# A change to a kernel

A Trainium2 kernel in Tile. Each change is traced through the code before it is run; then its result is given, and at the end why.

## The inputs

From the reference program:

~~~python
D_MODEL = 1024
BATCH = 1
SEQ = 256
DEPTH = 2
N_A = DEPTH // 2
N_B = DEPTH - N_A
MEM_LEN = 256
MEM_HEADS = 4
MEM_DH = D_MODEL // (2 * MEM_HEADS)
MEM_WIDTH = MEM_HEADS * MEM_DH
GLA_HEADS = 4
GLA_DV = D_MODEL // (2 * GLA_HEADS)
GLA_DK = GLA_DV // 2
GLA_QK = GLA_HEADS * GLA_DK
GLA_V = GLA_HEADS * GLA_DV
GLA_RANK = 16
GLA_TAU = 16.0
GLA_CHUNK = 64
NSA_HEADS = 8
NSA_GROUPS = 2
NSA_HPG = NSA_HEADS // NSA_GROUPS
NSA_DH = D_MODEL // (2 * NSA_HEADS)
NSA_WIDTH = NSA_HEADS * NSA_DH
KV_WIDTH = NSA_GROUPS * NSA_DH
CMP_BLOCK = 32
CMP_STRIDE = 16
CMP_HIDDEN = 256
SEL_BLOCK = 64
SEL_TOPN = 16
WINDOW = 512
Q_BLOCK = 128
FFN_DIM = ((8 * D_MODEL // 3 + 127) // 128) * 128
CONV_WIDTH = 3
EPS = 1e-6
A_PROJ = 2 * GLA_QK + 2 * GLA_V + GLA_RANK + MEM_WIDTH
B_PROJ = NSA_WIDTH + 3 * NSA_HEADS + MEM_WIDTH
SHARED_KV_PROJ = 6 * KV_WIDTH
F32 = jnp.float32
DEPTH_2 = 1
CHUNK = 64
N_META = 16
D_MIX = D_MODEL
D_ATTN = D_MIX // 2
HEAD_DIM = 64
D_POOL = D_MIX - D_ATTN
def setup_inputs(seed=0):
    out = dict(first_inputs(seed))
    for name, value in second_inputs(seed + 1).items():
        if name != "x":
            out[name + "_2"] = value
    return out
def setup_inputs(seed=0):
    import zlib
    import numpy as np
    out = dict(_drawn_inputs(seed))
    spreads = {}
    factors = {'g_mem': 8.0,
     'conv_b': 7.468,
     'a_b_alpha': 8.0,
     'a_g_head': 5.127,
     'g_kv': 8.0,
     'pe_k': 8.0,
     'pe_v': 2.681,
     'q_norm_w_2': 6.156,
     'k_norm_w_2': 8.0}
    for name, (base, spread) in spreads.items():
        noise = np.random.default_rng([zlib.crc32(name.encode()), seed]).standard_normal(out[name].shape)
        drawn = base * np.exp(spread * noise) if base else spread * noise
        out[name] = __import__('jax').numpy.asarray(drawn.astype(out[name].dtype))
    for name, factor in factors.items():
        out[name] = (out[name] * factor).astype(out[name].dtype)
    return out
~~~

## The kernel

This version passes the check below. Parts that the changes do not touch are left out, as marked.

~~~python
import numpy as np
import concourse.bass as bass
import concourse.tile as tile
from concourse import mybir
FT = mybir.dt.float32
FR = mybir.dt.float32r
I32 = mybir.dt.int32
U8 = mybir.dt.uint8
AF = mybir.ActivationFunctionType
OP = mybir.AluOpType
AX = mybir.AxisListType
PSUM = bass.MemoryType.PSUM
D, T, KD, META, LT, FF, NF = 1024, 256, 8, 16, 272, 2816, 22
# ... lines 14 to 23 stand in the diff
    return _blk(name, l, [(c0, 128)])
def _half(name, l, c0):
    return [_blk(name, l, [(c0, 512)])]
def _down(name, l, m):
# ... lines 28 to 31 left out
FGC = _blk("w_in_2", 0, [(1536, 8), (-1, 24)])
def _bq(j):
    return _blk("b_w_in", 0, [(64 * j, 64), (64 * (4 + j), 64)])
VSW = _blk("w_kv", None, [(3 * 128, 128), (5 * 128, 128)])
def _consts():
    c = {}
# ... lines 38 to 44 stand in the diff
        j, t = i[:, None], i[None, :]
        same = j // (2 * s) == t // (2 * s)
        second = (t % (2 * s)) >= s
        mid = (t // (2 * s)) * 2 * s + s
        lv.append((same & np.where(second, (j >= mid) & (j <= t), (j > t) & (j < mid))).astype(np.float32))
        mk.append((same & (j < mid)).astype(np.float32)[:, np.flatnonzero(second[0])])
    mk.append(np.eye(128, dtype=np.float32))
    c["mlev"] = np.concatenate(lv, 1)
    c["mpre"] = (i[:, None] <= i[None, :]).astype(np.float32)
    c["gmask"] = np.concatenate(mk, 1)
    t, s = i[:, None] + 128, np.arange(256)[None, :]
    c["dist"] = np.where(t >= s, t - s, 3.0e38).astype(np.float32)
    bc = []
    for tt in range(2):
        t = i[:, None, None, None] + 128 * tt
        j, g, n = np.arange(4)[None, :, None, None], np.arange(2)[None, None, :, None], np.arange(16)[None, None, None, :]
        d = t - (16 * n + 31)
        slope = 2.0 ** -(4.0 * g + j + 1.0)
        bc.append(np.where((d >= 0) & (n < 15), -slope * d, NEG).astype(np.float32).reshape(128, 128))
    c["distc"] = np.concatenate(bc, 1)
    c["hmask"] = (i[:, None] // 16 == np.arange(8)[None, :]).astype(np.float32)
    r = np.zeros((128, 128), np.float32)
# ... lines 67 to 70 left out
    c["four"] = (i[:, None] % 32 == np.arange(32)[None, :]).astype(np.float32)
    r = np.zeros((128, 128), np.float32)
    r[:16] = np.tile(np.eye(16, dtype=np.float32), (1, 8))
# ... lines 74 to 79 left out
for _k, _v in CONST.items():
    COFF[_k] = (_o, _v.shape[1])
    _o += _v.shape[1]
NCONST = _o
VOFF, _o = {}, 0
for _k, _n in (("g_mix0", 8), ("g_mix1", 8), ("g_ffn0", 8), ("g_ffn1", 8), ("g_mem0", 8), ("g_mem1", 8), ("g_kv", 8),
               ("g_final", 8), ("norm1", 8), ("norm2", 8), ("conv_w0", 66), ("conv_w1", 66), ("conv_b0", 22),
               ("conv_b1", 22), ("g_head", 1), ("qn", 1), ("kn", 1), ("pool_scale", 4), ("b_fg", 1), ("pe_k", 16),
# ... lines 88 to 91 left out
class Ev:
    def __init__(self):
        self.t = None
class Slots:
    def __init__(self, tiles):
        self.free = [(0.0, i, t) for i, t in enumerate(tiles)]
# ... lines 98 to 104 stand in the diff
LNEXP, EXPTANH, SILU = "natural_log_exp_and_others", "exp_and_others", "silu_and_others"
TABLES = {"Exp": (LNEXP, EXPTANH), "Ln": (LNEXP,), "Silu": (SILU,), "Tanh": (EXPTANH,)}
LOAD, TICK = 1.3, 3.4
HOP = {"P": 0.2, "V": 0.13, "S": 0.17, "G": 0.17, "D": 0.1}
class Sched:
    def __init__(self, nc):
        self.nc, self.exp_set = nc, LNEXP
        self.at = dict.fromkeys("PVSGD", 0.0)
        self.threads, self.now, self.hop, self.n, self.table, self.busy = [], 0.0, 0.0, 0, None, {}
    def spawn(self, gen, prio=5):
        th = Thread(gen, prio, self.now + self.hop, self.n)
        self.n += 1
        self.threads.append(th)
        self.threads.sort(key=lambda x: (x.prio, x.n))
        self._advance(th, None)
        return th.done
    def set(self, ev):
        ev.t = self.now + self.hop
    def give(self, slots, tile):
        slots.free.append((self.now + self.hop, self.n, tile))
        self.n += 1
    def _advance(self, th, value):
        keep = self.now, self.hop
# ... lines 128 to 135 stand in the diff
            self.threads.remove(th)
        self.now, self.hop = keep
    def _settle(self):
        moved = True
        while moved:
            moved = False
            for th in list(self.threads):
                it = th.item
                if it is None or isinstance(it, Op):
                    continue
                if isinstance(it, Slots):
                    if it.free:
                        best = min(it.free, key=lambda f: f[:2])
                        it.free.remove(best)
                        if best[0] > th.t:
                            th.t, th.eng = best[0], None
                        self._advance(th, best[2])
                        moved = True
                    continue
                evs = [it] if isinstance(it, Ev) else it
                if all(e.t is not None for e in evs):
                    last = max([e.t for e in evs], default=0.0)
                    if last > th.t:
                        th.t, th.eng = last, None
                    self._advance(th, None)
                    moved = True
    def tables(self, name):
# ... lines 163 to 168 stand in the diff
            dur *= 2
        left = dur
        while left > 0:
            n = min(left, (tick + 1) * TICK - start)
            self.busy[tick] = self.busy.get(tick, 0.0) + n * share
            left, start, tick = left - n, start + n, tick + 1
        return dur
    def run(self):
        while True:
            self._settle()
            best = None
            for th in self.threads:
# ... lines 181 to 199 stand in the diff
            th.t, th.eng = cost + dur + it.lat, it.eng
            self._advance(th, None)
def _n(ap):
    n = 1
    for s in ap.shape[1:]:
        n *= s
    return n
class Eng:
    def __init__(self, name, eng):
        self.name, self.eng = name, eng
    def __getattr__(self, op):
        f = getattr(self.eng, op)
        def make(out, *a, **k):
            n = _n(out)
            table = None
            if self.name == "S":
                if op == "activation":
                    func = str(a[1]).split(".")[-1]
                    table = func if func in TABLES else None
# ... lines 219 to 221 left out
            elif self.name == "V":
# ... lines 223 to 225 left out
                if op == "reciprocal":
# ... lines 227 to 232 left out
            return Op(self.name, d, lambda: f(out, *a, **k), table=table)
# ... lines 234 to 236 left out
        self.ev, self.uses, self.hi, self.lo = Ev(), 0, None, None
def _plan():
    s = _std
# ... lines 240 to 256 left out
def _chunks(plan):
    out, n, size = [], 0, 0
    for i, b in enumerate(plan):
# ... lines 260 to 280 left out
        self.sch, self.plan, self.dram, self.dma, self.V, self.S = sch, plan, dram, dma, V, S
# ... lines 282 to 333 left out
        self.ev = [Ev() for _ in range(n)]
def body(tc, io):
    from contextlib import ExitStack
    nc = tc.nc
    sch = Sched(nc)
    V, S, G = Eng("V", nc.vector), Eng("S", nc.scalar), Eng("G", nc.gpsimd)
    P = nc.tensor
    spawn, give = sch.spawn, sch.give
# ... lines 342 to 344 left out
    def slots(pl, n, shape, name, dt=FT):
        return Slots([pl.tile(shape, dt, name=f"{name}{i}") for i in range(n)])
    def dma(dst, src, q=None):
        n = _n(dst) * 4.0 * dst.shape[0]
        return Op("D", 0.05 + n / 370e3, lambda: (q or nc.sync).dma_start(dst, src), lat=2.0)
# ... lines 350 to 354 left out
    def pe(*calls, side=1):
        def fn():
            for o, a, b, s, e in calls:
                r = P.matmul(o, a, b, start=s, stop=e)
            return r
        cost = [mmcost(a, b) for _, a, b, _, _ in calls]
        op = Op("P", sum(cost) / side, fn)
        op.share = sum(c * a.shape[0] * _n(a) for c, (_, a, _, _, _) in zip(cost, calls)) / 16384.0 / op.dur
        op.n = len(calls)
        return op
    def tr(*calls):
        def fn():
            for o, a, b in calls:
                r = P.transpose(o, a, b)
            return r
        op = Op("P", 0.11 * len(calls), fn)
        op.share = calls[0][1].shape[0] * _n(calls[0][1]) / 16384.0
        op.n = len(calls)
        return op
    base = pool("base")
    W = Weights(sch, _plan(), io["w"], dma, V, S, slots(base, 2, [128, CHUNK], "wraw"),
                slots(base, NP, [128, PIECE], "whi", FR), slots(base, NP, [128, PIECE], "wlo", FR))
    sets = Slots([(base.tile([128, KD, LT], FR, name=f"xh{i}"), base.tile([128, KD, LT], FR, name=f"xl{i}"))
                  for i in range(2)])
    heads = (base.tile([128, KD, T], FR, name="ch"), base.tile([128, KD, T], FR, name="cl"))
    x = base.tile([128, KD, T], FT, name="x")
    mem = base.tile([128, KD, T], FT, name="mem")
    meta = base.tile([128, KD, META], FT, name="meta")
    vec = base.tile([128, NVEC], FT, name="vec")
    cst = base.tile([128, NCONST], FT, name="cst")
    sqs = slots(base, 3, [128, LT], "sqt")
    sums = slots(base, 3, [128, T], "sum")
    norms = Slots([(base.tile([128, 2], FT, name=f"nt{i}"), base.tile([128, T], FT, name=f"nb{i}")) for i in range(3)])
    tiny = slots(base, 12, [128, 32], "tiny")
# ... lines 389 to 394 stand in the diff
    def v3(t, a, n=None):
        n = n or 512 // a
        return t[:, :a * n].rearrange("p (a b) -> p a b", a=a)
    def C(name):
        o, n = COFF[name]
        return cst[:, o:o + n]
    def vcol(name, i=0):
        o, n = VOFF[name]
        return vec[:, o + i:o + i + 1]
    def vcols(name):
# ... lines 405 to 414 stand in the diff
            for i, (p, o, m) in enumerate(W.get(b)):
                kk = b[3] + i
                yield p.ev, st.ev[kk]
                wh, wl = p.hi[:, o:o + m], p.lo[:, o:o + m]
                xh, xl = cols(st.hi[:, kk, :]), cols(st.lo[:, kk, :])
                yield pe((ps, wh, xh, k == 0, False), (ps, wh, xl, False, False), (ps, wl, xh, False, k == n - 1))
                W.used(p)
                k += 1
    def mm3_tok(pss, blocks, st):
        n, k = sum(b[4] - b[3] for b in blocks), 0
        for b in blocks:
            for i, (p, o, m) in enumerate(W.get(b)):
# ... lines 427 to 436 left out
    def evac(ev, bank, *ops):
        def th():
            for o in ops:
                yield o
            give(acc, bank)
            sch.set(ev)
        spawn(th(), 2)
    def proj(b, st, nm, out, ev, scale=None, n=T, rb=None):
        bank = yield acc
        ps = bank[:sum(c for _, c in b[2]), :n]
        yield from mm3(ps, [b], st)
        p = out.shape[0]
        def th():
            yield nm.ev
            r = (nm.rb if rb is None else rb)[:p, :]
            if scale is None:
                yield V.tensor_mul(out, ps[:p, :], r)
            else:
                yield V.scalar_tensor_tensor(out, ps[:p, :], scale, r, op0=OP.mult, op1=OP.mult)
            give(acc, bank)
            sch.set(ev)
        spawn(th(), 2)
    def proj_tok(blocks, st, nm, outs, ev):
        bk = []
        for _ in range(2):
            b = yield acc
            bk.append(b)
        n = outs[0].shape[1]
        yield from mm3_tok([b[:, :n] for b in bk], blocks, st)
        def th():
            yield nm.ev
            for tt in range(2):
                yield S.activation(outs[tt], bk[tt][:, :n], AF.Copy, scale=nm.rt[:, tt:tt + 1])
                give(acc, bk[tt])
            sch.set(ev)
        spawn(th(), 2)
    def split(src, hi, lo):
        yield S.copy(hi, src)
        yield V.tensor_sub(lo, src, hi.bitcast(FT))
    def scaled_split(src, g, hi, lo):
        yield S.activation(hi, src, AF.Copy, scale=g)
        yield V.scalar_tensor_tensor(lo, src, g, hi.bitcast(FT), op0=OP.mult, op1=OP.subtract)
    def set_tile(src, g, st, m, after=(), cuts=((0, T, 0),)):
# ... lines 480 to 486 left out
        yield V.tensor_scalar(y.bitcast(I32), v.bitcast(I32), 1, None, op0=OP.logical_shift_right)
# ... lines 488 to 492 left out
    class Sum:
        def __init__(self, sq, n=T):
            self.sq, self.n, self.ev = sq, n, [Ev() for _ in range(KD)]
        def add(self, src, m, after=(), **kw):
# ... lines 497 to 509 left out
        bank = yield att
# ... lines 511 to 515 left out
        for tt in range(2):
            yield V.tensor_scalar(dg[:, tt, :], ident, rt[:, tt:tt + 1], None, op0=OP.mult)
        bank = yield att
        yield pe((bank[:, :256], ones, dg, True, True))
        give(diag, dg)
        for tt in range(2):
# ... lines 522 to 540 left out
    def residual(m, bank, sm, outs, after=()):
# ... lines 542 to 567 left out
    def mem_attend(mq, mq_ev, kT, k_ev, v, v_ev, st, ps_, pts):
# ... lines 569 to 587 left out
        def head(h):
            pT = yield pts
            evs = [Ev(), Ev()]
# ... lines 591 to 603 left out
    def ffn(l, fs, nm, ready, after, second=False):
        with tc.tile_pool(name=f"ffn{l}", bufs=1, reuse_waits="tile") as pl:
# ... lines 606 to 662 left out
    def load(ev, dst, src, prio=1):
# ... lines 664 to 671 left out
    def main():
# ... lines 673 to 681 left out
        sm = Sum(sq)
# ... lines 683 to 688 left out
        sch.exp_set = "natural_log_exp_and_others"
        with tc.tile_pool(name="gla", bufs=1, reuse_waits="tile") as pl:
            def t_(shape, name, dt=FT):
                return pl.tile(shape, dt, name=name)
# ... lines 693 to 746 left out
            at, ax = t_([128, 2, 2, 2, 128], "gat"), t_([128, 2, 2, 128], "gax")
# ... lines 748 to 828 left out
            def out_rows(tt):
# ... lines 830 to 836 left out
                for h in range(4):
                    calls.append((po[:, h, :], at[:, tt, h % 2, h // 2, :], v[:, tt, h * 128:h * 128 + 128], True, tt == 0))
                    if tt == 1:
                        calls.append((po[:, h, :], ax[:, h % 2, h // 2, :], v[:, 0, h * 128:h * 128 + 128], False, True))
                yield pe(*calls)
                on = (lt, la)[tt].rearrange("p a (b c) -> p (a b) c", c=128)
                for h in range(4):
                    yield S.activation(on[:, h, :], po[:, h, :], AF.Square, accum_out=ms[:, h:h + 1])
                yield V.tensor_scalar(ms[:, 0:4], ms[:, 0:4], 1.0 / 128.0, EPS, op0=OP.mult, op1=OP.add)
                yield from rsqrt(ms[:, 0:4], ro, ms[:, 8:12])
                yield V.tensor_mul(on, po, ro[:, :, None].to_broadcast([128, 4, 128]))
                give(att, bank)
                give(tiny, ms)
                bank = yield att
                pt = v3(bank, 4)
                yield tr(*[(pt[:, h, :], on[:, h, :], ident) for h in range(4)])
                yield silu_ev
                yield V.scalar_tensor_tensor(on, pt, vcol("g_head"), sr[:, :, c], op0=OP.mult, op1=OP.mult)
# ... lines 855 to 870 left out
            mq, mq_ev = t_([128, 4, T], "mq"), [Ev() for _ in range(4)]
            for h in range(4):
                yield from proj(_std("a_w_in", 0, 1552 + 128 * h), xs, nm, mq[:, h, :], mq_ev[h], mqscale)
# ... lines 874 to 877 left out
            e0, e1 = (yield e_), (yield e_)
            mkT, mv = e0.rearrange("p (a b) -> p a b", a=4), e1.rearrange("p (a b) -> p a b", a=2)
            mk_ev, mv_ev = [Ev() for _ in range(4)], Ev()
            mem_attend(mq, mq_ev, mkT, mk_ev, mv, mv_ev, heads_a, slots(pl, 3, [128, T], "mp"), slots(pl, 2, [128, 2, T], "mpT"))
# ... lines 882 to 889 left out
            yield [nm.ev]
        give(norms, nm.pair)
        fs, sq, nm = Set((yield sets)), (yield sums), Norm((yield norms))
        sm = Sum(sq)
# ... lines 894 to 902 stand in the diff
            b["sm"] = Sum(b["sq"])
        def after0(m, bank):
            residual(m, bank, ((b["sm"], {}),), ((b["ks"], vcol("g_kv", m), WHOLE), (b["qs"], vcol("g_mix1", m), WHOLE)))
# ... lines 906 to 914 stand in the diff
            def t_(shape, name, dt=FT):
                return pl.tile(shape, dt, name=name)
            ck2, ck2_ev = {n: t_([128, 2, 64], f"c{n}2") for n in "kv"}, Ev()
            cks = slots(pl, 2, [128, 4, 256], "ck1")
# ... lines 919 to 924 left out
            sv4, mkT = t_([128, 4, T], "sv4"), t_([128, 4, T], "mkT")
            mv = sv4.rearrange("p a b -> p (a b)").rearrange("p (a b) -> p a b", a=2)
            for i, n in enumerate("kv"):
                s0, s1, e0 = sv4[:, 2 * i, :], sv4[:, 2 * i + 1, :], Ev()
                src[n] = (s0, s1)
                yield from proj(_std("w_kv", None, 128 * i), ks, nm, s0, e0)
# ... lines 931 to 936 left out
            kbd, vbd, hT = t_([128, 32], "kbd"), t_([128, 8, 64], "vbd"), t_([128, 4, 32], "hT")
            vc, pcT = t_([32, 64], "vc"), t_([128, T], "pcT")
            cmp_ev, pc_ev, gate_ev, gates = Ev(), Ev(), Ev(), t_([128, 2, 24], "gates")
            q, q_ev = t_([128, 4, T], "nq"), [Ev() for _ in range(4)]
# ... lines 941 to 946 left out
            def ck_load(n, a, t):
                yield dma(t, io[f"w_c{n}1"][:, 4 * a:4 * a + 4, :])
                ck_box[n, a].append(t)
                sch.set(ck_box[n, a][0])
            spawn(ck_loads(), 3)
            def compress():
                flat, hq = t_([128, 16, 32], "flat"), t_([128, 2, 256], "hq")
                yield G.memset(flat, 0.0)
                for i, n in enumerate("kv"):
                    yield src_ev[n]
                    o = VOFF[f"pe_{n}"][0]
                    for half in range(2):
                        r = slice(half * 64, half * 64 + 64)
                        for g in range(2):
                            sv = src[n][0 if g == half else 1].rearrange("q (n r b) -> q r b n", r=8, b=2)
                            for jh in range(2):
                                yield V.tensor_add(flat[r, jh * 8:jh * 8 + 8, g * 16:g * 16 + 15], sv[r, :, half, jh:jh + 15],
                                                   vec[r, o + jh * 8:o + jh * 8 + 8, None].to_broadcast([64, 8, 15]))
                    sch.set(flat_ev[i])
                    pq = yield att
                    for a in range(4):
                        yield ck_box[n, a][0]
                        ck1 = ck_box[n, a][1]
                        yield pe(*[(pq[32 * b:32 * b + 32, :256], flat[:, 4 * b + a, :], ck1[:, b, :], a == 0, a == 3) for b in range(4)], side=4)
                        give(cks, ck1)
                    yield S.copy(hq[:, i, :], pq[:, :256])
# ... lines 973 to 1005 left out
                for tt in range(2):
                    bank = yield att
                    yield pe(*[(bank[:, j * 32:j * 32 + 32], q[:, j, tt * 128:tt * 128 + 128], kbd, True, True) for j in range(4)])
                    sc, mx = t_([128, 8, 16], f"csc{tt}"), t_([128, 8], f"cmx{tt}")
# ... lines 1010 to 1052 left out
            biases, p_, pTs = slots(pl, 4, [128, T], "nbias"), slots(pl, 4, [128, 2, T], "np"), [slots(pl, 6, [128, 2 * n, 128], f"npT{n}") for n in (1, 2)]
            pv_ev = [Ev() for _ in range(4)]
            def chain(j, g, tt, bias, pT, out):
# ... lines 1056 to 1062 left out
                mx, sm_ = t[:, 0:2], t[:, 2:4]
# ... lines 1064 to 1081 left out
                yield S.copy(pT[:, 0:2 * nk, :], pt)
                give(att, bank)
                sch.set(out)
            def heads_of(j):
# ... lines 1086 to 1088 left out
                bs, got, evs = [], {}, []
                for g in range(2):
                    b = yield biases
                    bs.append(b)
                    yield G.tensor_scalar(b, C("dist"), -2.0 ** -(4 * g + j + 1), None, op0=OP.mult)
                for tt in range(2):
                    for g in range(2):
                        got[g, tt] = yield pTs[tt]
                        evs.append(Ev())
                        spawn(chain(j, g, tt, bs[g], got[g, tt], evs[-1]), 3)
                yield evs
                for b in bs:
                    give(biases, b)
# ... lines 1102 to 1104 left out
                for tt in range(2):
                    nk, c = tt + 1, slice(tt * 128, tt * 128 + 128)
                    calls = [(po[g * 64:g * 64 + 64, c], vbd[:, 2 * j + g, :], pcT[:, c], True, False) for g in range(2)]
                    for b in range(2):
                        for k in range(nk):
                            for g in range(2):
                                calls.append((po[g * 64:g * 64 + 64, c], vsw[:, k, b * 128 + g * 64:b * 128 + g * 64 + 64],
                                              got[g, tt][:, b * nk + k, :], False, b == 1 and k == nk - 1))
                    yield pe(*calls, side=2)
# ... lines 1114 to 1121 left out
            mq, mq_ev = t_([128, 4, T], "mq"), [Ev() for _ in range(4)]
            for h in range(4):
                yield from proj(_std("b_w_in", 0, 536 + 128 * h), qs, nm, mq[:, h, :], mq_ev[h], mqscale)
# ... lines 1125 to 1129 left out
            mem_attend(mq, mq_ev, mkT, mk_ev, mv, mv_ev, heads_b, slots(pl, 2, [128, T], "mp"), slots(pl, 2, [128, 2, T], "mpT"))
# ... lines 1131 to 1137 left out
        give(norms, nm.pair)
        give(norms, nm_mem.pair)
        fs, sq, nm = Set((yield sets)), (yield sums), Norm((yield norms))
        sm = Sum(sq)
# ... lines 1142 to 1150 stand in the diff
            c["s4"], c["shh"] = Sum(c["sq4"]), Sum(c["sqh"])
            spawn(meta_rows(c["hs"]), 4)
        def meta_rows(hs):
            msq = yield tiny
            t = yield tiny
            for j in range(KD):
                yield S.activation(t[:, :META] if j else msq[:, :META], meta[:, j, :], AF.Square)
                if j:
                    yield V.tensor_add(msq[:, :META], msq[:, :META], t[:, :META])
                yield from scaled_split(meta[:, j, :], vcol("norm1", j), hs.hi[:, j, 128:144], hs.lo[:, j, 128:144])
            bank = yield att
            yield pe((bank[0:16, 0:1], msq[:, :META], ones[:, 0:1], True, True))
            yield V.tensor_scalar(t[0:16, 0:1], bank[0:16, 0:1], 1.0 / D, EPS, op0=OP.mult, op1=OP.add)
            yield from rsqrt(t[0:16, 0:1], t[0:16, 1:2], t[0:16, 2:3])
            yield V.tensor_scalar(msq[0:16, 0:16], ident[0:16, 0:16], t[0:16, 1:2], None, op0=OP.mult)
            yield pe((bank[:, 16:32], ones[0:16, :], msq[0:16, 0:16], True, True))
            yield S.copy(rb2[:, 128:144], bank[:, 16:32])
            give(att, bank)
            give(tiny, msq)
            give(tiny, t)
            sch.set(rm_ev)
        def after1(m, bank):
            residual(m, bank, ((c["s4"], {}), (c["shh"], {"scale": vcol("g_final", m)})),
# ... lines 1174 to 1183 stand in the diff
        def both_norms():
            yield s4.ev[KD - 1]
            a, b = (yield tiny), (yield tiny)
            yield from mean_tok(sq4, a[:, 0:2])
            give(sums, sq4)
            yield from rsqrt(a[:, 0:2], nm4.rt, a[:, 2:4])
            yield shh.ev[KD - 1]
            bank = yield att
            yield pe(*[(bank[:, tt:tt + 1], sqh[:, tt * 128:tt * 128 + 128], ones[:, 0:1], True, True) for tt in range(2)])
            give(sums, sqh)
            yield V.tensor_mul(b[:, 0:2], bank[:, 0:2], nm4.rt)
            give(att, bank)
            yield V.tensor_mul(b[:, 0:2], b[:, 0:2], nm4.rt)
            yield V.tensor_scalar(b[:, 0:2], b[:, 0:2], 1.0 / D, EPS, op0=OP.mult, op1=OP.add)
            yield from rsqrt(b[:, 0:2], a[:, 0:2], a[:, 2:4])
# ... lines 1199 to 1204 stand in the diff
            spawn(hidden(), 6)
        def hidden():
            yield from bcast_tok(nm4.rt, (nm4.rb[:, 0:128], nm4.rb[:, 128:256]))
            yield hs.ev
            for m in range(KD):
                yield V.scalar_tensor_tensor(x[:, m, :], x[:, m, :], vcol("g_final", m), nm4.rb, op0=OP.mult, op1=OP.mult)
# ... lines 1211 to 1219 stand in the diff
            def t_(shape, name, dt=FT):
                return pl.tile(shape, dt, name=name)
# ... lines 1222 to 1255 stand in the diff
                yield V.memset(one8, 1.0)
                yield f_ev
                yield S.activation(f1, f1, AF.Identity, bias=vec[0:8, VOFF["b_fg"][0]:VOFF["b_fg"][0] + 1])
                yield S.activation(f2, f1, AF.Abs)
                yield S.activation(f2, f2, AF.Exp, scale=-1.0)
                yield S.activation(f2, f2, AF.Ln, bias=1.0)
                yield V.scalar_tensor_tensor(f1, f1, 0.0, f2, op0=OP.min, op1=OP.subtract)
                init = 0.0
                for a, b in ((128, 144), (0, 128), (144, 272)):
                    yield V.tensor_tensor_scan(cum[:, a:b], one8[:, a:b], f1[:, a:b], init, OP.mult, OP.add)
# ... lines 1266 to 1268 left out
                yield tr((pt[:, 0, :], cum[:, 0:128], ident[0:8, 0:8]), (pt[:, 1, :], cum[:, 144:272], ident[0:8, 0:8]))
                yield S.copy(cumt, pt)
# ... lines 1271 to 1273 left out
            biases = Slots([(pl.tile([128, 144], FT, name=f"fbias0_{i}"), pl.tile([128, LT], FT, name=f"fbias1_{i}")) for i in range(3)])
            p_ = slots(pl, 4, [128, LT], "fp")
            pms, pmT, pm_ev = [t_([128, 8, 16], f"pm{tt}") for tt in range(2)], t_([128, T], "pmT"), Ev()
            pT = {(h, tt): t_([128, tt + 1, 128], f"fpT{h}_{tt}") for h in range(8) for tt in range(2)}
            qn_ev, kn_ev = [Ev() for _ in range(4)], [Ev() for _ in range(4)]
            p_ev = {(h, tt): Ev() for h in range(8) for tt in range(2)}
            def head(h):
# ... lines 1281 to 1308 stand in the diff
                yield S.activation(p[:, 0:n], p[:, 0:n], AF.Exp, bias=mx, accum_out=sm_)
                yield V.reciprocal(sm_, sm_)
                yield V.tensor_scalar(p[:, 0:n], p[:, 0:n], sm_, None, op0=OP.mult)
                give(tiny, t)
                bank = yield att
                pt = v3(bank, tt + 1, 128)
                yield tr(*[(pt[:, i, :], p[:, a:a + 128], ident) for i, a in enumerate((0, 144)[:tt + 1])])
                yield G.tensor_copy(pms[tt][:, h, :], p[:, 128:144])
                give(p_, p)
                yield V.tensor_copy(pT[h, tt], pt)
                give(att, bank)
                sch.set(p_ev[h, tt])
# ... lines 1321 to 1340 stand in the diff
                yield list(p_ev.values())
                bank = yield att
                yield tr(*[(bank[:, tt * 128:tt * 128 + 128], pms[tt].rearrange("p a b -> p (a b)"), ident) for tt in range(2)])
                yield S.copy(pmT, bank[:, 0:256])
# ... lines 1345 to 1347 left out
            us, ss = slots(pl, 2, [128, LT], "pu"), slots(pl, 2, [128, LT], "pss")
            pooled = slots(pl, 2, [128, T], "pooled")
            def pooling(g, bank):
                yield nm2.ev
                u = yield us
                for (a, b), o in (((128, 144), 0), ((0, 128), 16), ((144, 272), 144)):
                    yield V.tensor_mul(u[:, o:o + b - a], bank[:, a:b], rb2[:, a:b])
                give(acc, bank)
                s = u
                for i in range(g + 1):
                    d, o = 1 << i, (1 << (i + 1)) - 1
                    s2 = yield ss
                    yield G.tensor_add(s2[:, o:], s[:, o:], s[:, o - d:LT - d])
                    if s is not u:
# ... lines 1362 to 1364 left out
                yield V.scalar_tensor_tensor(pd, s[:, 16:], 1.0 / (2 << g), u[:, 16:], op0=OP.mult, op1=OP.subtract)
# ... lines 1366 to 1371 left out
                yield from scaled_split(bank[:, :T], vcol("pool_scale", g), heads_c.hi[:, 4 + g, :], heads_c.lo[:, 4 + g, :])
                give(att, bank)
                sch.set(heads_c.ev[4 + g])
            for g in range(4):
                bank = yield acc
                yield from mm3(bank[:, :LT], [_std("w_in_2", 0, 1544 + 128 * g)], hs)
                spawn(pooling(g, bank), 3)
            v, vm, vmb = t_([128, 2, 512], "fv"), t_([16, 512], "fvm"), t_([128, 8, 64], "vmb")
            vts, v_ev, vm_ev = slots(pl, 2, [128, LT], "vt"), [Ev() for _ in range(4)], Ev()
            def values(j, vt, ev):
# ... lines 1382 to 1384 left out
                yield tr(*[(pv[0:b - a, i, :], vt[:, a:b], ident) for i, (a, b) in enumerate(((0, 128), (144, 272), (128, 144)))])
                give(vts, vt)
                yield S.copy(v[:, :, j * 128:j * 128 + 128], pv[:, 0:2, :])
                yield S.copy(vm[:, j * 128:j * 128 + 128], pv[0:16, 2, :])
                give(att, bank)
                sch.set(v_ev[j])
            def meta_values():
                yield v_ev
                bank = yield att
                yield pe((bank, C("repm")[0:16, :], vm, True, True))
                yield V.tensor_mul(vmb, v3(bank, 8), C("hmask")[:, :, None].to_broadcast([128, 8, 64]))
                give(att, bank)
                sch.set(vm_ev)
            for j in range(4):
                e1 = Ev()
                vt = yield vts
                yield from proj(_std("w_in_2", 0, 1024 + 128 * j), hs, nm2, vt, e1, n=LT)
                spawn(values(j, vt, e1), 3)
            spawn(meta_values(), 3)
            give(sets, hs.pair)
            def mix(j):
# ... lines 1406 to 1410 left out
                for tt in range(2):
                    c = slice(tt * 128, tt * 128 + 128)
                    for i in range(tt + 2):
                        for e in range(2):
                            h = 2 * j + e
                            o = po[e * 64:e * 64 + 64, c]
                            if i <= tt:
                                calls.append((o, v[:, i, h * 64:h * 64 + 64], pT[h, tt][:, i, :], i == 0, False))
                            else:
                                calls.append((o, vmb[:, h, :], pmT[:, c], False, True))
                yield pe(*calls, side=2)
# ... lines 1422 to 1427 left out
            def first(m, bank):
                part[m] = residual(m, bank, (), (), (h_ev,))
            yield from out_half("w_out_2", 4, heads_c, first)
            yield heads_c.ev
        fs, sq, nm = Set((yield sets)), (yield sums), Norm((yield norms))
        sm = Sum(sq)
# ... lines 1434 to 1442 stand in the diff
                yield V.tensor_add(y[:, :T], bank[:, :T], x[:, m, :])
                give(acc, bank)
                yield dma(io["out"][m], y[:, :T], )
                give(sqs, y)
            spawn(th(), 1)
        yield from ffn(2, fs, nm, tuple, last, second=True)
    with tc.manual_schedule():
        sch.tables(LNEXP)
        spawn(main(), 9)
# ... lines 1452 to 1458 stand in the diff
def _layout(inputs, plan):
    a = {k: np.asarray(v) for k, v in inputs.items()}
    def src(b):
        w = a[b[0]]
        return w if b[1] is None else w[b[1]]
    bo = a["b_w_out"]
    a["b_w_out"] = np.concatenate([bo[:, 0:512].reshape(-1, 2, 4, 64, D).transpose(0, 2, 1, 3, 4).reshape(-1, 512, D),
                                   bo[:, 512:]], 1)
    w = np.zeros(NW, np.float32)
# ... lines 1468 to 1480 left out
    vec = np.zeros((128, NVEC), np.float32)
    def put(name, v):
        o, n = VOFF[name]
        vec[:v.shape[0], o:o + n] = v
# ... lines 1485 to 1495 left out
    put("qn", np.concatenate([a["q_norm_w_2"][0]] * 2)[:, None])
    put("kn", np.concatenate([a["k_norm_w_2"][0]] * 2)[:, None])
# ... lines 1498 to 1501 left out
    wal = np.zeros((64, 256), np.float32)
    wal[0:16] = a["a_w_alpha"][0]
    wal[32] = a["a_b_alpha"][0]
    sel = np.zeros((8, 8, 128), np.float32)
    for h in range(8):
        sel[h, h] = -1.0
    def feat(v):
        return np.ascontiguousarray(v.T.reshape(KD, 128, -1).transpose(1, 0, 2))
    def ktiles(v):
        return np.ascontiguousarray(v.reshape(-1, 128, v.shape[1]).transpose(1, 0, 2))
    def quarters(v):
        return np.ascontiguousarray(v.reshape(4, 4, 128, 256).transpose(2, 1, 0, 3).reshape(128, 16, 256))
    return {
        "w": w, "x": feat(a["x"][0]), "mem": feat(a["mem"][0]), "meta": feat(a["meta_tokens_2"]), "vec": vec,
        "cst": np.concatenate(list(CONST.values()), 1), "gcst": np.concatenate(list(GCONST.values()), 1), "gmask": GMASK,
        "sel": sel.reshape(8, 1024), "w_alpha": wal,
        "w_ck1": quarters(a["w_ck1"]), "w_cv1": quarters(a["w_cv1"]), "w_ck2": ktiles(a["w_ck2"]),
        "w_cv2": ktiles(a["w_cv2"]), "w_pool": np.ascontiguousarray(a["w_pool_2"][0].transpose(1, 0, 2)),
# ... lines 1520 to 1522 left out
          "w_cv1": (128, 16, 256), "w_ck2": (128, 2, 64), "w_cv2": (128, 2, 64), "w_pool": (128, 4, 128)}
def build():
    import concourse.bacc as bacc
# ... lines 1526 to 1532 stand in the diff
    from concourse.bass_utils import run_bass_kernel_spmd
    nc, plan = build()
    arrays = _layout(inputs, plan)
    r = run_bass_kernel_spmd(nc, [{f"in_{n}_dram": v for n, v in arrays.items()}], core_ids=[0])
    out = r.results[0]["out_0_dram"]
    return np.ascontiguousarray(out.reshape(D, T).T).reshape(1, T, D)
~~~

## The check

Each version is built for the chip and then run in the instruction-level simulator with its race detector on. The run must end, and the outputs must be finite and agree with the reference within bounds. A version can fail by a data race, a semaphore race, a deadlock, NaN or inf, wrong values, a read of memory that it has not written, or a refusal by the build. The simulator fills memory that was never written with NaN and refuses most reads of bytes that still belong to an earlier tile. Tile gives a tile its slot at its first write; tiles of one tag take their slots in the order in which the code first writes them, while other ready work may be reordered; a deadlock over slots is found when the kernel is built. The race detector takes semaphore waits and drains, with what follows from them, as order. Queue order serves between TensorE's matmuls and transposes, except in the row-tile case below; on another engine it does not order a compute instruction's write after an earlier compute instruction's read, whatever the distance. It also counts as data races, when nothing orders them, two engines on one PSUM bank and 32-partition quadrant, reads included; two matmuls from different row tiles of one tiling mode into one bank and quadrant; and two Pool instructions in which different Q7 cores both read or both write the same 16 partitions, the cores being counted from each operand's start partition. A wait on an engine's compute instruction covers its earlier compute instructions. Most reads of SBUF or PSUM bytes last written under another tensor's name are refused, padding included.

## Change 1, to the kernel above

~~~diff
--- before.py
+++ after.py
@@ -14,10 +14,7 @@
 EPS = 1e-6
 NEG = -3.0e38
 CHUNK, PIECE, NW = 2048, 1024, 37322752
-DEBUG = False
 NP = 4
-TC = {}
-LOG = None
 def _blk(name, l, cols, k0=0, k1=8):
     return (name, l, tuple(cols), k0, k1)
 def _std(name, l, c0):
@@ -38,7 +35,7 @@
     i = np.arange(128)
     c["ident"] = np.eye(128, dtype=np.float32)
     c["ones"] = np.ones((128, 128), np.float32)
-    c["blk"] = (i[:, None] // 64 == i[None, :] // 64).astype(np.float32)
+    c["half"] = (i[:, None] // 64 == np.arange(2)[None, :]).astype(np.float32)
     c["msuf"] = (i[:, None] > i[None, :]).astype(np.float32)
     lv, mk = [], []
     for s in (64, 32, 16, 8, 4, 2, 1):
@@ -98,7 +95,10 @@
         self.n = len(tiles)
 class Op:
     def __init__(self, eng, dur, fn, lat=0.0, table=None):
-        self.eng, self.dur, self.fn, self.lat, self.table = eng, dur, fn, lat, table
+        self.eng, self.dur, self.fn, self.lat, self.table, self.alt = eng, dur, fn, lat, table, None
+    def __or__(self, other):
+        self.alt = other
+        return self
 class Thread:
     def __init__(self, gen, prio, t, n):
         self.gen, self.prio, self.t, self.n, self.item, self.eng, self.done = gen, prio, t, n, None, None, Ev()
@@ -128,8 +128,6 @@
         self.now, self.hop = th.t, HOP.get(th.eng, 0.0)
         try:
             th.item = th.gen.send(value)
-            if LOG is not None and isinstance(th.item, Slots): th.why = "slot " + str(th.item.free[0][2] if th.item.free else th.item.n)[:40]
-            elif LOG is not None and not isinstance(th.item, Op): th.why = "ev"
         except StopIteration:
             th.item = None
             th.done.t = th.t
@@ -163,6 +161,10 @@
         self.table = name
         self.nc.scalar.preload_act_table_set(name)
         self.at["S"] += LOAD
+    def cost(self, th, op):
+        hop = 0.0 if th.eng is None or op.eng == th.eng in "PD" else HOP[th.eng]
+        load = LOAD if op.table and self.table not in TABLES[op.table] else 0.0
+        return max(self.at[op.eng], th.t + hop) + load
     def array(self, start, dur, share):
         tick = int(start / TICK)
         if self.busy.get(tick - 1, 0.0) < 0.37 * TICK:
@@ -181,19 +183,18 @@
                 it = th.item
                 if not isinstance(it, Op):
                     continue
-                hop = 0.0 if th.eng is None or it.eng == th.eng in "PD" else HOP[th.eng]
-                start = max(self.at[it.eng], th.t + hop)
-                cost = start + (LOAD if it.table and self.table not in TABLES[it.table] else 0.0)
+                cost = self.cost(th, it)
+                if it.alt is not None and self.cost(th, it.alt) + it.alt.dur < cost + it.dur:
+                    it = it.alt
+                    cost = self.cost(th, it)
                 if best is None or cost < best[0] - 1e-9:
-                    best = (cost, start, th)
+                    best = (cost, it, th)
             if best is None:
                 assert not self.threads, [(t.prio, t.gen.__name__, type(t.item)) for t in self.threads]
                 return max(self.at.values())
-            cost, start, th = best
-            it = th.item
+            cost, it, th = best
             if it.table and self.table not in TABLES[it.table]:
                 self.tables(self.exp_set if it.table == "Exp" else TABLES[it.table][0])
-            if LOG is not None: old = self.at[it.eng]; r = it.fn(); LOG.append((it.eng, old, cost, it.dur, th.gen.__name__, getattr(th, "why", ""), th.gen.gi_frame.f_lineno, th.gen.gi_yieldfrom.gi_frame.f_lineno if th.gen.gi_yieldfrom is not None else 0, th.prio, getattr(it, 'n', 1), getattr(getattr(r, 'ins', r), 'name', None), id(th)))
             else: it.fn()
             dur = it.dur if it.eng != "P" else self.array(cost, it.dur, it.share)
             self.at[it.eng] = cost + dur
@@ -389,6 +390,7 @@
     diag = slots(base, 1, [128, 2, 128], "dg")
     rb2 = base.tile([128, LT], FT, name="rb2")
     gfn = base.tile([128, KD], FT, name="gfn")
+    rco, rsq = base.tile([128, 10], FT, name="rco"), base.tile([128, 10], FT, name="rsq")
     banks = pool("banks", space=PSUM)
     acc = slots(banks, 4, [128, 512], "acc")
     att = slots(banks, 4, [128, 512], "att")
@@ -405,10 +407,6 @@
         o, n = VOFF[name]
         return vec[:, o:o + n]
     ident, ones = C("ident"), C("ones")
-    def dbg(name, ap):
-        if DEBUG:
-            d = nc.dram_tensor("dbg_" + name, tuple(ap.shape), FT, kind="ExternalOutput").ap()
-            nc.gpsimd.dma_start(d, ap)
     def mm3(ps, blocks, st, cols=lambda a: a):
         n, k = sum(b[4] - b[3] for b in blocks), 0
         for b in blocks:
@@ -894,9 +892,6 @@
         yield from out_half("a_w_out", 4, heads_a, lambda m, bank: residual(
             m, bank, ((sm, {}),), ((fs, vcol("g_ffn0", m), WHOLE),), (part[m],)))
         norm_rows(nm, sm, sq)
-        if DEBUG:
-            yield sm.ev
-            dbg("x_mix0", x)
         b = {}
         def ready0():
             b["ks"], b["qs"], b["nm"], b["sq"] = Set((yield sets)), Set((yield sets)), Norm((yield norms)), (yield sums)
@@ -906,9 +901,6 @@
         yield from ffn(0, fs, nm, ready0, after0)
         ks, qs, nm = b["ks"], b["qs"], b["nm"]
         norm_rows(nm, b["sm"], b["sq"])
-        if DEBUG:
-            yield b["sm"].ev
-            dbg("x_ffn0", x)
         sch.exp_set = "exp_and_others"
         heads_b = Set(heads)
         with tc.tile_pool(name="nsa", bufs=1, reuse_waits="tile") as pl:
@@ -1142,9 +1134,6 @@
         yield from out_half("b_w_out", 4, heads_b, lambda m, bank: residual(
             m, bank, ((sm, {}),), ((fs, vcol("g_ffn1", m), WHOLE),), (part[m],)))
         norm_rows(nm, sm, sq)
-        if DEBUG:
-            yield sm.ev
-            dbg("x_mix1", x)
         rm_ev, c = Ev(), {}
         def ready1():
             c["hs"], c["sq4"], c["sqh"] = Set((yield sets), w=LT), (yield sums), (yield sums)
@@ -1174,10 +1163,6 @@
                      ((c["hs"], gfn[:, m:m + 1], ((0, 128, 0), (128, 128, 144))),))
         yield from ffn(1, fs, nm, ready1, after1)
         hs, sq4, sqh, s4, shh = c["hs"], c["sq4"], c["sqh"], c["s4"], c["shh"]
-        if DEBUG:
-            yield s4.ev
-            yield shh.ev
-            dbg("x_ffn1", x)
         nm2, nm4 = Norm(), Norm((yield norms))
         nm2.rb = rb2
         h_ev = Ev()
@@ -1199,6 +1184,18 @@
             yield V.tensor_mul(a[:, 0:2], a[:, 0:2], nm4.rt)
             yield rm_ev
             yield from bcast_tok(a[:, 0:2], (rb2[:, 0:128], rb2[:, 144:272]))
+            bank = yield att
+            yield pe((bank[:, 0:1], rb2[0:1, 16:144], ones[0:1, 0:1], True, True))
+            yield V.tensor_copy(a[:, 4:5], a[:, 1:2])
+            yield V.tensor_copy(a[:, 1:2], a[:, 0:1])
+            yield V.tensor_copy(a[:, 2:4], bank[:, 0:1].to_broadcast([128, 2]))
+            yield V.tensor_copy(a[:, 5:6], a[:, 4:5])
+            give(att, bank)
+            yield V.tensor_copy(rco[:, 0:6], a[:, 0:6])
+            yield V.tensor_copy(rco[:, 6:8], a[:, 0:2])
+            yield V.tensor_copy(rco[:, 8:10], a[:, 4:6])
+            yield V.scalar_tensor_tensor(rsq, rco, 1.0 / 64.0, rco, op0=OP.mult, op1=OP.mult)
+            yield V.tensor_scalar(rco[:, 6:10], rco[:, 6:10], -0.5, None, op0=OP.mult)
             sch.set(nm2.ev)
             give(tiny, a)
             give(tiny, b)
@@ -1211,9 +1208,6 @@
             give(norms, nm4.pair)
             sch.set(h_ev)
         spawn(both_norms(), 1)
-        if DEBUG:
-            yield h_ev
-            dbg("h", x)
         sch.exp_set = "natural_log_exp_and_others"
         heads_c = Set(heads)
         with tc.tile_pool(name="fox", bufs=1, reuse_waits="tile") as pl:
@@ -1222,34 +1216,52 @@
             sel, wpool, sel_ev, wp_ev = t_([8, 1024], "sel"), t_([128, 4, 128], "wpool"), Ev(), Ev()
             load(sel_ev, sel, io["sel"], 5)
             load(wp_ev, wpool, io["w_pool"], 5)
-            coef, coef_ev = t_([128, 2], "coef"), Ev()
+            coef, coef_ev = t_([128, 1], "coef"), Ev()
             q, k = t_([128, 4, T], "fq"), t_([128, 4, LT], "fk")
-            hn = [slots(pl, 2, [128, LT], f"hn_{n}") for n in "myz"]
+            hns, hnd = slots(pl, 2, [128, LT + T], "hns"), slots(pl, 2, [128, 24], "hnd")
+            rq, rqi = t_([128, 4, 2, 2], "rq"), t_([128, 4, 2, 2], "rqi")
             def coefs():
-                yield V.tensor_scalar(coef[:, 0:1], vcol("qn"), -0.0625, None, op0=OP.mult)
-                yield V.tensor_scalar(coef[:, 1:2], vcol("kn"), -0.5, None, op0=OP.mult)
+                yield V.scalar_tensor_tensor(coef, vcol("qn"), -0.0625, vcol("kn"), op0=OP.mult, op1=OP.mult)
                 sch.set(coef_ev)
             spawn(coefs(), 4)
-            def head_norm(buf, n, cf, ev, out):
-                yield ev, coef_ev
-                s = yield sqs
-                yield S.activation(s[:, :n], buf, AF.Square)
-                bank = yield att
-                yield pe((bank[:, :n], C("blk"), s[:, :n], True, True))
-                give(sqs, s)
-                mt, yt, zt = (yield hn[0]), (yield hn[1]), (yield hn[2])
-                mn, y, z = mt[:, :n], yt[:, :n], zt[:, :n]
-                yield V.tensor_scalar(mn, bank[:, :n], 1.0 / 64.0, EPS, op0=OP.mult, op1=OP.add)
-                give(att, bank)
-                yield S.activation(y, mn, AF.Ln)
+            def squares(bank, n, s, out, scale, ev):
+                if scale is None:
+                    yield S.copy(out, bank[:, :n]) | V.tensor_copy(out, bank[:, :n])
+                else:
+                    yield coef_ev
+                    yield S.activation(out, bank[:, :n], AF.Copy, scale=scale)
+                yield S.activation(s, bank[:, :n], AF.Square)
+                give(acc, bank)
+                sch.set(ev)
+            def head_norm(j, s, evs, q_out, k_out):
+                yield evs
+                d = yield hnd
+                v, y, z = d[:, 0:10], d[:, 10:20], d[:, 20:24]
+                bank = yield att
+                half = C("half")
+                yield pe(*[(bank[:, 2 * i:2 * i + 2], s[:, a:a + 128], half, True, True) for i, a in enumerate((0, 16, 144, LT, LT + 128))])
+                give(hns, s)
+                yield nm2.ev
+                yield V.tensor_mul(v, bank[:, 0:10], rsq)
+                give(att, bank)
+                yield V.tensor_scalar(v, v, EPS, None, op0=OP.add)
+                yield S.activation(y, v, AF.Ln)
                 yield S.activation(y, y, AF.Exp, scale=-0.5)
-                yield V.tensor_mul(z, y, y)
-                yield V.tensor_mul(z, z, mn)
-                yield V.scalar_tensor_tensor(z, z, 3.0, y, op0=OP.subtract, op1=OP.mult)
-                yield V.scalar_tensor_tensor(buf, buf, cf, z, op0=OP.mult, op1=OP.mult)
-                for sl, t in zip(hn, (mt, yt, zt)):
-                    give(sl, t)
-                sch.set(out)
+                yield V.tensor_mul(v, v, y)
+                yield V.tensor_mul(v, v, y)
+                yield V.scalar_tensor_tensor(y, v, 3.0, y, op0=OP.subtract, op1=OP.mult)
+                yield V.tensor_mul(y, y, rco)
+                rqj = rq[:, j].rearrange("p a b -> p (a b)")
+                bank = yield att
+                yield pe(*[(bank[e * 64:e * 64 + 64, o:o + n], y[:, 2 * i + e:2 * i + e + 1].to_broadcast([128, 64]), ident[:, a:a + n], True, True)
+                           for i, (o, a, n) in enumerate(((0, 0, 128), (128, 112, 16), (144, 0, 128))) for e in range(2)], side=2)
+                yield V.tensor_copy(rqj, y[:, 6:10])
+                yield V.reciprocal(rqi[:, j].rearrange("p a b -> p (a b)"), rqj)
+                give(hnd, d)
+                sch.set(q_out)
+                yield V.tensor_mul(k[:, j, :], bank[:, :LT], k[:, j, :])
+                give(att, bank)
+                sch.set(k_out)
             f1, f2, cum, one8 = t_([8, LT], "f1"), t_([8, LT], "f2"), t_([8, LT], "cum"), t_([8, LT], "one8")
             cumt, f_ev, cum_ev = t_([128, 2, 8], "cumt"), Ev(), Ev()
             def forget():
@@ -1281,28 +1293,31 @@
                 j = h // 2
                 yield cum_ev, sel_ev
                 yield qn_ev[j], kn_ev[j]
-                both = yield biases
+                both, t = (yield biases), (yield tiny)
                 bank = yield att
                 yield pe((bank[:, :LT], sel[:, h * 128:h * 128 + 128], cum, True, True))
                 ends = []
                 for tt in range(2):
                     n = 144 if tt == 0 else LT
                     b = both[tt]
-                    yield S.activation(b[:, 0:n], bank[:, 0:n], AF.Identity, bias=cumt[:, tt, h:h + 1])
+                    ri = rqi[:, j, tt, h % 2:h % 2 + 1]
+                    yield V.tensor_mul(t[:, tt:tt + 1], cumt[:, tt, h:h + 1], ri)
+                    yield S.activation(b[:, 0:n], bank[:, 0:n], AF.Identity, scale=ri, bias=t[:, tt:tt + 1])
                     ends.append(Ev())
                     spawn(chain(h, tt, n, b, ends[tt]), 3)
                 give(att, bank)
+                give(tiny, t)
                 yield ends
                 give(biases, both)
             def chain(h, tt, n, b, end):
                 j, r, d0 = h // 2, slice((h % 2) * 64, (h % 2) * 64 + 64), 144 * tt
                 yield G.affine_select(b[:, d0:d0 + 128], b[:, d0:d0 + 128], pattern=[[-1, 128]], compare_op=OP.is_ge,
-                                      fill=NEG, base=0, channel_multiplier=1)
+                                      fill=-1.0e30, base=0, channel_multiplier=1)
                 p, t = (yield p_), (yield tiny)
                 bank = yield att
                 yield pe((bank[:, :n], q[r, j, tt * 128:tt * 128 + 128], k[r, j, 0:n], True, True))
                 mx, sm_ = t[:, 0:1], t[:, 1:2]
-                yield V.tensor_tensor_reduce(p[:, 0:n], bank[:, :n], b[:, 0:n], 1.0, -3.4e38, OP.add, OP.max, mx)
+                yield V.tensor_tensor_reduce(p[:, 0:n], bank[:, :n], b[:, 0:n], rq[:, j, tt, h % 2:h % 2 + 1], -3.4e38, OP.add, OP.max, mx)
                 give(att, bank)
                 sch.set(end)
                 yield V.tensor_scalar(mx, mx, -1.0, None, op0=OP.mult)
@@ -1321,20 +1336,15 @@
             order = _second_order()
             yield from proj(order[0], hs, nm2, f1, f_ev, n=LT)
             for j in range(4):
-                e1, e2 = Ev(), Ev()
-                yield from proj(_std("w_in_2", 0, 512 + 128 * j), hs, nm2, k[:, j, :], e1, n=LT)
-                spawn(head_norm(k[:, j, :], LT, coef[:, 1:2], e1, kn_ev[j]), 3)
+                evs = [Ev(), Ev()]
+                sj = yield hns
+                bank = yield acc
+                yield from mm3(bank[:, :LT], [_std("w_in_2", 0, 512 + 128 * j)], hs)
+                spawn(squares(bank, LT, sj[:, :LT], k[:, j, :], coef, evs[0]), 2)
                 bank = yield acc
                 yield from mm3(v3(bank, 2, 128), [_std("w_in_2", 0, 128 * j)], hs, strided)
-                def qev(j=j, bank=bank, e2=e2):
-                    yield nm2.ev
-                    for tt in range(2):
-                        yield V.tensor_mul(q[:, j, tt * 128:tt * 128 + 128], bank[:, tt * 128:tt * 128 + 128],
-                                           rb2[:, 144 * tt:144 * tt + 128])
-                    give(acc, bank)
-                    sch.set(e2)
-                spawn(qev(), 2)
-                spawn(head_norm(q[:, j, :], T, coef[:, 0:1], e2, qn_ev[j]), 3)
+                spawn(squares(bank, T, sj[:, LT:], q[:, j, :], None, evs[1]), 2)
+                spawn(head_norm(j, sj, evs, qn_ev[j], kn_ev[j]), 3)
                 for h in (2 * j, 2 * j + 1):
                     spawn(head(h), 3)
             def meta_probs():
@@ -1434,9 +1444,6 @@
         yield from out_half("w_out_2", 0, heads_c, lambda m, bank: residual(
             m, bank, ((sm, {}),), ((fs, vcol("norm2", m), WHOLE),), (part[m],)))
         norm_rows(nm, sm, sq)
-        if DEBUG:
-            yield sm.ev
-            dbg("h_mix", x)
         def last(m, bank):
             def th():
                 y = yield sqs
@@ -1452,7 +1459,6 @@
         end = sch.run()
     assert not W.blocks
     ctx.close()
-    print("scheduled", end)
     return W.plan, end
 def strided(a):
     return bass.AP(tensor=a.tensor, offset=a.offset, ap=[list(a.ap[0]), [144, 2], [1, 128]])
@@ -1526,7 +1532,7 @@
     nc = bacc.Bacc("TRN2", target_bir_lowering=False, num_devices=1)
     io = {n: nc.dram_tensor(f"in_{n}_dram", s, FT, kind="ExternalInput").ap() for n, s in SHAPES.items()}
     io["out"] = nc.dram_tensor("out_0_dram", (KD, 128, T), FT, kind="ExternalOutput").ap()
-    with tile.TileContext(nc, **TC) as tc:
+    with tile.TileContext(nc) as tc:
         plan, _ = body(tc, io)
     return nc, plan
 def kernel(**inputs):
~~~

### Trace

1. Inventory, in diff order.
 - Globals `DEBUG`, `TC`, `LOG` go.
 - Constant `blk` [128,128] becomes `half` [128,2].
 - `Op` gains `alt` and `__or__`.
 - `_advance` loses two `LOG` lines.
 - `Sched.cost` is new, and `run` uses it. The `if LOG is not None: ...` line before `else: it.fn()` is deleted.
 - `rco` and `rsq` [128,10] are added in `base`.
 - `dbg` and all `if DEBUG` blocks go.
 - `both_norms` fills `rco`/`rsq` through an `att` bank.
 - `head_norm` is rebuilt: `squares`, `hns` [128,528], `hnd` [128,24], `rq`, `rqi`.
 - `head` and `chain` rescale the bias by `rqi` and the scores by `rq`. The fill becomes -1.0e30.
 - The projection loop feeds `squares` from `acc` banks.
 - `print` and `**TC` go.

2. Removed names. Are `LOG`, `DEBUG` or `TC` read anywhere in the printed result? The two `_advance` lines, the `run` line, `dbg` and `TileContext(nc, **TC)` all change in the same diff. The `if DEBUG` blocks held waits such as `yield sm.ev`, but they never ran with `DEBUG = False`, so no live wait is lost.

3. The dispatch in `run`. The lines after the change are, in order:
 `if it.table and self.table not in TABLES[it.table]:`
 `self.tables(self.exp_set if it.table == "Exp" else TABLES[it.table][0])`
 `else: it.fn()`
 `dur = it.dur if it.eng != "P" else ...`
 The hunk header gives 19 lines before and 18 after. Counting context and additions gives 3+4+2+3+1+2+1+2 = 18, so the `else` really is a surviving context line. Before, it paired with `if LOG is not None`. Which `if` does it pair with now? It stands at the same indentation as the table test, so it binds there, and the Python is legal.

4. Cases by hand. For an op with `table=None` (every V, G, P and D op, and S.copy), the condition is false and `it.fn()` runs. For an Exp with `self.table == LNEXP`, the condition is false and it runs. For a Silu with `self.table == LNEXP`, `TABLES["Silu"] = (SILU,)`, so the condition is true. `self.tables(SILU)` emits the preload, and `it.fn()` is not called. Then `self.at` moves, `_advance(th, None)` resumes the thread, and the activation was never emitted. Every op that causes a table switch is dropped, and its events are still set in the scheduler's model.

5. Do switches occur? `body` starts with `sch.tables(LNEXP)`. The gla block waits on `silu_ev` before using `sr`, and Eng names Silu as a table function. `out_rows` reads `sr[:, :, c]`. After Silu, the attention softmaxes need Exp, whose sets are LNEXP and EXPTANH, so the first one switches and is dropped. `exp_set` later becomes EXPTANH for nsa and LNEXP again for fox. In fox, Ln accepts only LNEXP, and `ffn(1)` lies between, whose body is not printed. Several drops are therefore certain, whatever the schedule.

6. What a dropped op leaves behind. There are two shapes.
 (a) In place, as in `S.activation(f2, f2, AF.Exp, scale=-1.0)`: `f2` keeps |f|, and `Ln` with bias 1 gives ln(1+|f|). This is finite and wrong.
 (b) Into a fresh destination, as in `S.activation(y, v, AF.Ln)` with `y = d[:, 10:20]`, or an Exp with `accum_out=sm_` followed by `V.reciprocal(sm_, sm_)`. If dropped on a slot's first use, the next line reads bytes never written through that tile. The memory-attention softmax runs soon after the first Silu with its own new tiles `mp` and `mpT`, but its Exp line is left out, as are the Silu lines in gla and `ffn`.

7. Does Tile add the missing write or refuse? Nothing printed restores it. Tile derives dependencies from the instructions that are issued, and this one is not. A table preload writes no tile.

8. `alt`: `S.copy(...) | V.tensor_copy(...)` builds two Ops through `Eng`, and only the chosen `it` is dispatched. Both read an `acc` bank and write `out`, and ScalarE and VectorE may both read PSUM. The following Square reads the same bank on S. If V took the copy, could the two engines sit on one bank at once? Tile serializes two engines on one bank, and the Trainium skill's PSUM page demands exactly that guard. Sound.

9. `half` matmuls. The lhsT is `s[:, a:a+128]`, and the output [128,2] sits at column 2i. Windows 0, 16, 144, 272 and 400 end at 400+128 = 528 = LT+T, inside `hns`. For k, window 16 covers columns 16..143, whose rows 112..127 are the 16 meta columns 128..143. The rebroadcast uses `ident[:, 112:128]` into output columns 128:144, which matches.

10. `rco`. `bank[:, 0:1]` takes `rb2[0:1, 16:144]` as lhsT with K=1, giving the norm per column. `a[:, 4:5]` saves tt 1 before `a[:, 1:2]` is overwritten. Columns 0:6 become (r0,r0,rm,rm,r1,r1), and 6:10 (r0,r0,r1,r1). `rsq` is computed before the -0.5 scaling and uses the unscaled values. `rb2[:, 128:144]` is written by `meta_rows` before `rm_ev`, and `yield rm_ev` precedes the read. `rco` is written before `sch.set(nm2.ev)`, and `head_norm` yields `nm2.ev` before using it.

11. Signs. `y` becomes (v·y²-3)·y, with the old `y` on the right, which is -2 times the rsqrt. q's factor with -0.5 is positive. For k, the -2 meets coef's -0.0625, giving 0.125·qn·kn. The score is (qk + b/rq)·rq, and rq is positive, so the mask stays negative. -1.0e30 times rq remains very negative. Correct algebra.

12. `rq[:, j, tt, e]` has order (tt, e), and `y[:, 6:10]` is (q window 0 halves, q window 1 halves). They agree. The broadcast stationary writes partitions e·64..+64 with K=128, so each e has its own quadrants and full rows.

13. Weighing. The rewritten normalisation traces clean. The orphaned `else` makes the build omit each activation that changes the table set, on every schedule. In-place victims would yield only wrong numbers. A victim with a new destination is met as a read of unwritten bytes and stops the run before any comparison. Several switches occur, among them the first Exp after the first Silu, which probably writes a fresh softmax tile and its sum. Because those lines are not printed, wrong values remain the main alternative. The forecast is a read of memory never written.

Verdict before the run: it reads memory that it has not written, or goes out of bounds (chance of passing: 4 in 100).

### Result

The version read memory that it had not written, or went out of bounds.

~~~text
RuntimeError: Attempt to read data for sbuf tensor tiny4_95 (id: 43) accessed memory that's uninitialized
~~~

## Trying a fix

Steps 3 to 6 found this: the surviving `else: it.fn()` skips every operation that switches tables. `tiny4_95` (id 43) is a tile of the `tiny` slots; a skipped write, likely an Exp's `accum_out`, left it unwritten. Every operation needs its call after any preload.

~~~diff
--- before.py
+++ after.py
@@ -196,5 +196,5 @@
             if it.table and self.table not in TABLES[it.table]:
                 self.tables(self.exp_set if it.table == "Exp" else TABLES[it.table][0])
-            else: it.fn()
+            it.fn()
             dur = it.dur if it.eng != "P" else self.array(cost, it.dur, it.share)
             self.at[it.eng] = cost + dur
~~~

With the call unconditional, each chosen operation is issued once, after the preload when its table is absent, so the write into `tiny` comes back. The scheduler's times and slot order stay as they were. The new risk is a fault the early stop hid, in the rebuilt `head_norm`, `rco` or bias scaling. Steps 9 to 12 hold for the windows, factors and signs, so a pass is likely. Chance of passing: 91 in 100.

The patched version passed the check.

The pass confirms that restoring the unconditional call cures the fault. It cannot say which dropped write left the tile unwritten: "likely an Exp's `accum_out`" was a guess, and the run does not test it. The patch gives up nothing of the change and adds no order. The printed lines show no other place to mend. The rewritten normalisation passed only together with this line, and the patched version was not run on a chip.

## Why change 1 failed

The deciding rule is Python's: an `else` joins the `if` at its own indentation just before it, and the code alone shows which one that is. Before the change that was `if LOG is not None: ...`, whose two branches both called `it.fn()`, so every chosen op was emitted whatever its table. On a chip (not run) the dropped activations would be equally absent, so consumers would take stale bytes and results would be wrong.

The trace in hindsight. The forecast was right. Steps 3 and 4 decided it, and both hold. Step 13 rested on left-out lines in guessing the first victim to be "a fresh softmax tile and its sum"; the message gives a `tiny` tile, which fits a sum but does not settle it. The result settles the doubt between an unwritten read and wrong values. The pass of the patched version shows that the rewritten normalisation of steps 8 to 12 meets the check once every op is emitted.

To carry over. When the `if` branch of an `if`/`else` pair is deleted and the `else` stays, check which earlier statement the surviving `else` now joins, and take one case through each side to see whether the call in it is still reached whenever it should be.
